# A change to a kernel

A Trainium2 kernel in raw Bass. Each change is traced through the code before it is run; then its result is given, and at the end why.

## The inputs

From the reference program:

~~~python
D_MODEL = 1024
BATCH = 1
SEQ = 1024
DEPTH = 1
DEC_BATCH = 8
DEC_SEQ = 8
PAST_LEN = 2048
PAGE_SIZE = 128
MIX_WIDTH = D_MODEL
DA_WIDTH = MIX_WIDTH // 2
DA_HEAD_DIM = 64
DA_HEADS = DA_WIDTH // (2 * DA_HEAD_DIM)
HG_WIDTH = MIX_WIDTH - DA_WIDTH
HG_EXPAND = 128
HG_HEADS = HG_WIDTH // HG_EXPAND
HG_DV = HG_WIDTH // HG_HEADS
HG_CHUNK = 64
Q_BLOCK = 128
N_GROUPS = 4
EXPERTS_PER_GROUP = 4
N_EXPERTS = N_GROUPS * EXPERTS_PER_GROUP
TOP_K_INNER = 2
EXPERT_FF = D_MODEL // 4
IN_COLS = 3 * DA_WIDTH + 4 * HG_WIDTH
EPS = 1e-6
NEG_INF = -1e30
kernel_name = "hymba_diffattn_hgrn2_hiermoe_step"
~~~

The reference program's inputs, by name, type and shape:

~~~text
x_prompt: float32 [1, 1024, 1024]
x_sample: float32 [8, 8, 1024]
cache_k: float32 [1, 160, 128, 4, 128]
cache_v: float32 [1, 160, 128, 4, 128]
state_hgrn: float32 [1, 8, 4, 128, 128]
page_table: int32 [8, 16]
norm1_w: float32 [1, 1024]
w_in: float32 [1, 1024, 3584]
q_norm_w: float32 [1, 64]
k_norm_w: float32 [1, 64]
lambda_q1: float32 [1, 64]
lambda_k1: float32 [1, 64]
lambda_q2: float32 [1, 64]
lambda_k2: float32 [1, 64]
subln_w: float32 [1, 128]
hg_lb: float32 [2, 512]
hg_norm_w: float32 [1, 128]
w_out: float32 [1, 1024, 1024]
norm2_w: float32 [1, 1024]
w_router_grp: float32 [1, 1024, 4]
b_router_grp: float32 [1, 4]
w_router_exp: float32 [1, 1024, 16]
b_router_exp: float32 [1, 16]
w_gate: float32 [1, 16, 1024, 256]
w_up: float32 [1, 16, 1024, 256]
w_down: float32 [1, 16, 256, 1024]
~~~

## The kernel

This version passes the check below. Parts that the changes do not touch are left out, as marked.

~~~python
from contextlib import ExitStack
import concourse.bass as bass
from concourse import mybir
F32 = mybir.dt.float32
I32 = mybir.dt.int32
U8 = mybir.dt.uint8
ALU = mybir.AluOpType
ACT = mybir.ActivationFunctionType
AX = mybir.AxisListType
D = 1024
KD = D // 128
SEQ = 1024
NT = SEQ // 128
DB, DS = 8, 8
NS = DB * DS
TOK = SEQ + NS
TILES = NT + 1
GROUPS = [(0, 384), (384, 384), (768, 320)]
HEADS = 4
PAGE = 128
PAGES = 16
PG = 4
# ... lines 23 to 28 stand in the diff
NEG = -1e30
LAM_INIT = 0.2
# ... lines 31 to 34 left out
class Steps:
    def __init__(self, eng, sem):
        self.eng, self.sem, self.n, self.turn, self.per = eng, sem, 0, 0, 0
    def __call__(self, ins):
        ins.then_inc(self.sem, 1)
        self.n += 1
    def wait(self):
        self.eng.wait_ge(self.sem, self.turn * self.per + self.n)
    def begin(self, turn, per):
        self.turn, self.per, self.start = turn, per, self.n
    def end(self, turns):
        assert self.n - self.start == self.per, (self.n - self.start, self.per)
        self.n = self.start + turns * self.per
        self.turn, self.per = 0, 0
def rows(t):
    return 128 if t < NT else NS
def cols(t):
    return slice(t * 128, t * 128 + rows(t))
def build(nc, a, out):
    with ExitStack() as ctx:
        m = Named()
        sb = lambda n, s, dt=F32: ctx.enter_context(nc.sbuf_tensor(n, s, dt))
        m.ident = sb("ident", [128, 128])
        m.ones = sb("ones", [128, 128])
# ... lines 59 to 62 left out
        m.n2w = sb("n2w", [128, KD])
# ... lines 64 to 69 left out
        m.lb1 = sb("lb1", [128, HEADS])
        m.mixT = sb("mixT", [128, KD, TOK])
# ... lines 72 to 77 stand in the diff
        hgrn_phase(nc, a, out, m)
# ... lines 79 to 90 stand in the diff
                                                 act_func_set_id=LN_EXP_SET, ins=[], outs=[]))
def column(v, n):
    return v.rearrange("(p o) -> p o", o=1)
def norm_phase(nc, a, m):
    with ExitStack() as ctx:
        sb, sem = scope(nc, ctx)
        xb = sb("n_xb", [128, 2, D])
        junk = sb("n_junk", [128, D])
# ... lines 99 to 106 left out
        hs = sb("n_hs", [128, HEADS])
        x_in = [sem("n_x_in0"), sem("n_x_in1")]
        w_in = sem("n_w_in")
# ... lines 110 to 112 left out
        pool_step = sem("n_pool_step")
        transposed = sem("n_transposed")
# ... lines 115 to 120 stand in the diff
                 (m.n2w[:, :], a.norm2_w[0, :].rearrange("(c p) -> p c", p=128)),
                 (m.qw[0:64, :], column(a.q_norm_w[0, :], 64)),
# ... lines 123 to 131 left out
        def _(pool):
            step = Steps(pool, pool_step)
            for t, v in ((m.ident, 0.0), (m.ones, 1.0 / 128), (m.halves, 0.0), (m.causal, 0.0), (m.eps, EPS)):
                step(pool.memset(t[:, :], v))
            step(pool.memset(m.coef[:, 0:1], 1.0))
            step(pool.memset(m.qbd[:, :, :, :], 0.0))
            step.wait()
            step(pool.affine_select(out=m.ident[:, :], in_=m.ident[:, :], compare_op=ALU.not_equal, fill=1.0,
                                    base=0, pattern=[[-1, 128]], channel_multiplier=1))
            step(pool.affine_select(out=m.causal[:, :], in_=m.causal[:, :], compare_op=ALU.is_ge, fill=NEG,
                                    base=0, pattern=[[-1, 128]], channel_multiplier=1))
            step.wait()
            step(pool.memset(m.halves[0:64, 0:64], 1.0 / 64))
            step.wait()
            step(pool.memset(m.halves[64:128, 64:128], 1.0 / 64))
            step.wait()
        POOL_ALL = 11
        @block.sync
        def _(sp):
            def load(t, u, free):
                if free is not None:
                    sp.wait_ge(xs_ready, free)
                n = 128 if not isinstance(t, int) or t < NT else NS
                src = xp[t, :, :] if n == 128 else a.x_sample.rearrange("b t d -> (b t) d")
                sp.dma_start(xb[0:n, u, :], src).then_inc(x_in[u], 16)
            load(0, 0, None)
            load(1, 1, None)
            with nc.allow_non_contiguous_dma("small weight vectors"):
                for dst, src in SMALL:
                    sp.dma_start(dst, src).then_inc(w_in, 16)
            with sp.Fori(1, NT // 2) as j:
                for u in range(2):
                    load(j * 2 + u, u, j * 2 + u - 1)
            load(NT, 0, NT - 1)
# ... lines 166 to 249 left out
def attention_phase(nc, a, out, m):
    w_in_d = a.w_in[0, :, :].rearrange("(k p) c -> p k c", p=128)
    with ExitStack() as ctx:
        sb, sem = scope(nc, ctx)
# ... lines 254 to 267 left out
        w_in = [sem(f"a_w_in{n}") for n in "qkv"]
# ... lines 269 to 276 left out
        stored = sem("a_stored")
        saved = sem("a_saved")
        scored, max_ready, exp_done = sem("a_scored"), sem("a_max_ready"), sem("a_exp_done")
        a_ready, at_done, at_ready, av_done = sem("a_a_ready"), sem("a_at_done"), sem("a_at_ready"), sem("a_av_done")
# ... lines 281 to 286 stand in the diff
        def _(sp):
            kp = out.k_prompt[0, 0, :, :, :].rearrange("(t p) h e -> h p t e", p=128)
# ... lines 289 to 291 left out
            sp.sem_inc(stored, 1)
            with sp.Fori(0, HEADS) as h:
                for n, w in enumerate((wq, wk, wv)):
                    sp.wait_ge(projected[n] if n < 2 else v8_done, h + 1)
                    sp.dma_start(w[:, :, :], w_in_d[:, :, bass.ds(h * 128 + n * 512, 128)]).then_inc(w_in[n], 16)
                sp.wait_ge(v_ready, h + 1)
                sp.dma_start(vp[h, :, :, :], v[:, 0:NT, :]).then_inc(stored, 16)
                sp.dma_start(vs[h, :, :], v[0:NS, NT, :]).then_inc(stored, 16)
                sp.wait_ge(kt_ready, h + 1)
                sp.dma_start(kp[h, :, :, :], kt[:, 0:NT, :]).then_inc(stored, 16)
                sp.dma_start(ks[h, :, :], kt[0:NS, NT, :]).then_inc(stored, 16)
# ... lines 303 to 308 stand in the diff
                for mm in range(2):
                    o = m.qbd[64 * mm:64 * mm + 64, h, :, 8 * mm:8 * mm + 8]
                    i = qT[64 * mm:64 * mm + 64, SEQ:TOK].rearrange("p (b t) -> p b t", b=DB)
                    pool.tensor_copy(o, i).then_inc(saved, 1)
                    pool.wait_ge(saved, h * 3 + mm + 1 + 1)
                pool.wait_ge(k_ready, h + 1)
                pool.tensor_copy(m.kS[:, h, :], kT[:, SEQ:TOK]).then_inc(saved, 1)
                pool.wait_ge(saved, h * 3 + 3 + 1)
        @block.tensor
        def _(pe):
# ... lines 319 to 336 left out
            with pe.Fori(0, HEADS) as h:
# ... lines 338 to 358 left out
                def score(i):
                    L = (i + 1) * 128
# ... lines 361 to 390 left out
        def _(act):
# ... lines 392 to 394 left out
            with act.Fori(0, HEADS) as h:
# ... lines 396 to 409 left out
                def exps(i):
                    L = (i + 1) * 128
# ... lines 412 to 416 left out
                for i in range(NT):
                    act.wait_ge(at_done, h * NT + i + 1 + 1)
                    L = (i + 1) * 128
# ... lines 420 to 436 left out
        def _(dve):
            step = Steps(dve, dve_step)
            dve.sem_inc(head_done, 1)
            with dve.Fori(0, HEADS) as h:
# ... lines 441 to 456 left out
                def maxes(i):
                    L = (i + 1) * 128
# ... lines 459 to 466 left out
                for i in range(NT):
                    L = (i + 1) * 128
# ... lines 469 to 484 left out
def hgrn_phase(nc, a, out, m):
# ... lines 486 to 488 left out
    ORDER = ("f", "q", "v", "g")
    FIRST = {"q": 1536, "f": 2048, "v": 2560, "g": 3072}
    with ExitStack() as ctx:
        sb, sem = scope(nc, ctx)
# ... lines 493 to 501 left out
        sg, q, g, f, kk, lf, b, eb, qe, kd, oT, so, ro = (sb(f"h_{n}", [128, TOK]) for n in (
            "sg", "q", "g", "f", "kk", "lf", "b", "eb", "qe", "kd", "oT", "so", "ro"))
        E = sb("h_E", [128, 2, TOK])
        X = sb("h_X", [128, 2, TOK])
# ... lines 506 to 509 left out
        S = sb("h_S", [128, NT + 1, 128])
# ... lines 511 to 513 left out
        w_in = {n: sem(f"h_w_in_{n}") for n in ORDER}
# ... lines 515 to 517 left out
        s_in, stored = sem("h_s_in"), sem("h_stored")
# ... lines 519 to 527 left out
            "at_zero", "o_done", "o_squared", "o_meaned", "o_read", "ro_ready", "head_done"))
# ... lines 529 to 534 stand in the diff
            c = 1 << lv
            wd = TOK if lv < SAMPLE_LEVELS else SEQ
            x = t[:, 0:wd].rearrange("p (n two c) -> p n two c", two=2, c=c)
            n = wd // (2 * c)
            return x[:, :, 0, :], x[:, :, 1, :], x[:, :, 0, c - 1:c].to_broadcast([128, n, c])
        @block.sync
        def _(sp):
            state = a.state_hgrn[0, :, :, :, :].rearrange("b h k v -> h k b v")
            new = out.hgrn_sample[0, :, :, :, :].rearrange("b h k v -> h k b v")
            sp.sem_inc(stored, 1)
            with sp.Fori(0, HEADS) as h:
                for n in ORDER:
                    sp.wait_ge(v8_done if n == "v" else projected[n], h + 1)
                    sp.dma_start(w[n][:, :, :], w_in_d[:, :, bass.ds(h * 128 + FIRST[n], 128)]).then_inc(w_in[n], 16)
                sp.wait_ge(head_done, h + 1)
                sp.dma_start(Ss[:, :, :], state[h, :, :, :]).then_inc(s_in, 16)
                sp.wait_ge(s_ready, h * 2 + 2)
                sp.dma_start(out.hgrn_prompt[0, 0, h, :, :], S[:, NT, :]).then_inc(stored, 16)
                sp.dma_start(new[h, :, :, :], Sn[:, :, :]).then_inc(stored, 16)
# ... lines 554 to 559 stand in the diff
            pool.memset(keep[:, :], 1.0).then_inc(iota_done, 1)
            pool.wait_ge(iota_done, 4)
            pool.memset(keep[:, 0:SEQ].rearrange("p (n c) -> p n c", c=128)[:, :, 0:1], 0.0).then_inc(iota_done, 1)
            pool.memset(keep[:, SEQ:TOK].rearrange("p (n c) -> p n c", c=DS)[:, :, 0:1], 0.0).then_inc(iota_done, 1)
            with pool.Fori(0, HEADS) as h:
                pool.wait_ge(o_done, h + 1)
                pool.sem_inc(gate_pool, 1)
# ... lines 567 to 572 left out
                for lv in range(LEVELS):
# ... lines 574 to 577 left out
                    ke, _, _ = halves(kk, lv)
                    _, qo, _ = halves(q, lv)
                    ee, eo, _ = halves(E[:, u, :], lv)
                    xe, xo, _ = halves(X[:, u, :], lv)
# ... lines 582 to 584 left out
        def _(pe):
# ... lines 586 to 807 left out
def decode_phase(nc, a, out, m):
    KEYS = PAGES * PAGE
    with ExitStack() as ctx:
        sb, sem = scope(nc, ctx)
        pt = sb("d_pt", [1, DB * PAGES], I32)
# ... lines 813 to 816 left out
        KT = sb("d_KT", [128, 2, HEADS, PG * PAGE])
# ... lines 818 to 852 left out
        block = ctx.enter_context(nc.Block())
# ... lines 854 to 858 left out
        def requests(eng, unit):
            unit(0, 0, None)
            with eng.Fori(0, DB // 2 - 1) as i:
# ... lines 862 to 864 left out
        @block.sync
        def _(sp):
            sp.dma_start(pt[:, :], a.page_table.rearrange("(o b) n -> o (b n)", o=1)).then_inc(pt_in, 16)
            sp.wait_ge(pt_in, 16)
# ... lines 869 to 877 stand in the diff
                        if j == 0 and g == 0 and not early:
                            sp.wait_ge(av_done, b - 1)
                            sp.sem_inc(gate, 1)
                        sp.dma_start(K[:, s, j, :], kc[page, :, :]).then_inc(k_in[s], 16)
                        sp.dma_start(V[:, u, g * PG + j, :], vc[page, :, :]).then_inc(v_in[u], 16)
                sp.dma_start(Vn[:, u, :], out.v_sample[0, b, :, :, :].rearrange("t h e -> t (h e)")).then_inc(v_in[u], 16)
            load(0, 0, True)
            load(1, 1, True)
# ... lines 886 to 889 left out
        def _(pool):
            pool.memset(pat0[:, :], 0.0).then_inc(iota_done, 1)
            pool.memset(pat1[:, :], 0.0).then_inc(iota_done, 1)
            pool.iota(pr[:, :], [[0, 1]], base=0, channel_multiplier=1).then_inc(iota_done, 1)
            pool.iota(tk[:, :], [[1, DS]], base=0, channel_multiplier=0).then_inc(iota_done, 1)
            pool.wait_ge(iota_done, 4)
            for p, base in ((pat0, 0), (pat1, -DS)):
                v = p[:, :].rearrange("p (h t) -> p h t", h=HEADS)
                pool.affine_select(out=v, in_=v, compare_op=ALU.not_equal, fill=1.0, base=base,
                                   pattern=[[-32, HEADS], [-1, DS]], channel_multiplier=1).then_inc(iota_done, 1)
        @block.tensor
        def _(pe):
            def scores(b, u, first):
                for g in range(NPG):
                    pe.wait_ge(k_in[g % 2], (b * 2 + g // 2 + 1) * PG * 16)
                    for h in range(HEADS):
# ... lines 906 to 909 left out
                        for j in range(PG):
                            ins = pe.transpose(m.ps[:, 4 + h % 2, j * 128:j * 128 + 128],
# ... lines 912 to 1032 left out
def mix_phase(nc, a, m):
    NR = NG + NE
    with ExitStack() as ctx:
        sb, sem = scope(nc, ctx)
        wo = sb("m_wo", [128, KD, D])
        wr = sb("m_wr", [128, KD, NR])
        br = sb("m_br", [128, NR])
        xb = sb("m_xb", [128, 2, D])
        hs = sb("m_hs", [128, 2, D])
        ss = sb("m_ss", [128, 2])
        LG = sb("m_LG", [128, TILES, NR])
        place = sb("m_place", [128, TILES, EG])
# ... lines 1045 to 1050 stand in the diff
        mixed, h_ready, squared, hs_ready, transposed, evacuated, routed, logits = (sem(f"m_{n}") for n in (
# ... lines 1052 to 1057 stand in the diff
        wrg = a.w_router_grp[0, :, :].rearrange("(k p) n -> p k n", p=128)
# ... lines 1059 to 1065 stand in the diff
                src = xp[t, :, :] if t < NT else a.x_sample.rearrange("b t d -> (b t) d")
                sp.dma_start(xb[0:n, u, :], src).then_inc(x_in[u], 16)
                if t == 0:
                    for n in range(2):
                        sp.dma_start(wo[:, :, n * 512:n * 512 + 512], wo_d[:, :, n * 512:n * 512 + 512]).then_inc(wo_in[n], 16)
                    with nc.allow_non_contiguous_dma("small router weights"):
                        sp.dma_start(wr[:, :, 0:NG], wrg).then_inc(wr_in, 16)
# ... lines 1073 to 1083 stand in the diff
                u, n = t % 2, rows(t)
                for b in range(2):
                    if t == 0:
                        pe.wait_ge(wo_in[b], 16)
                    if t >= 2:
                        pe.wait_ge(h_ready, 2 * (t - 2) + b + 1)
                    for k in range(KD):
                        ins = pe.matmul(m.ps[0:n, 2 * u + b, :], m.mixT[:, k, cols(t)], wo[:, k, b * 512:b * 512 + 512],
                                        start=(k == 0), stop=(k == KD - 1))
                    ins.then_inc(mixed, 1)
            def route(t):
                u, n = t % 2, rows(t)
                pe.wait_ge(hs_ready, t + 1)
                for b in range(2):
                    if t >= 1:
                        pe.wait_ge(evacuated, 2 * (t - 1) + b + 1)
                    for c in range(4):
                        k = 4 * b + c
                        ins = pe.transpose(m.ps[:, 4 + b, c * 128:c * 128 + n], hs[0:n, u, k * 128:k * 128 + 128],
                                           m.ident[0:n, 0:n])
                    ins.then_inc(transposed, 1)
# ... lines 1105 to 1108 left out
                    pe.wait_ge(logits, t - 1)
                for k in range(KD):
# ... lines 1111 to 1121 stand in the diff
            step = Steps(act, act_step)
            for t in range(TILES):
                u, n = t % 2, rows(t)
# ... lines 1125 to 1130 stand in the diff
                step.wait()
                step(act.activation(ss[0:n, u:u + 1], ss[0:n, u:u + 1], ACT.Exp, scale=-0.5))
                step.wait()
                act.activation(hs[0:n, u, :], m.Y[0:n, t, :], ACT.Copy, scale=ss[0:n, u:u + 1]).then_inc(hs_ready, 1)
# ... lines 1135 to 1137 left out
            act.activation(w2[:, :], w2[:, :], ACT.Exp).then_inc(exp2_done, 1)
        @block.vector
        def _(dve):
            step = Steps(dve, dve_step)
            def add_x(t):
                u, n = t % 2, rows(t)
                dve.wait_ge(x_in[u], (t // 2 + 1) * 16)
                for b in range(2):
# ... lines 1146 to 1152 stand in the diff
                if t + 1 < TILES:
                    add_x(t + 1)
                for b in range(2):
                    dve.wait_ge(transposed, 2 * t + b + 1)
                    i = m.ps[:, 4 + b, :].rearrange("p (c n) -> p c n", c=4)[:, :, 0:n]
                    wn = m.n2w[:, 4 * b:4 * b + 4].unsqueeze(2).to_broadcast([128, 4, n])
                    dve.tensor_tensor(m.xT[:, 4 * b:4 * b + 4, cols(t)], i, wn, ALU.mult).then_inc(evacuated, 1)
# ... lines 1160 to 1162 left out
                dve.tensor_tensor(LG[0:n, t, :], m.ps[0:n, 6 + u, 0:NR], br[0:n, :], ALU.add).then_inc(logits, 1)
            dve.wait_ge(logits, TILES)
            wide = lambda x: x[:, :].unsqueeze(2).to_broadcast([128, TILES, EG])
            def do(ins):
                step(ins)
                step.wait()
# ... lines 1169 to 1182 left out
            do(dve.tensor_tensor(t16[:, :, :, :], E4, ohg[:, :, :].unsqueeze(3).to_broadcast([128, TILES, NG, EG]), ALU.mult))
            do(dve.tensor_reduce(es[:, :, :], t16[:, :, :, :].rearrange("p t g e -> p t e g"), AX.X, ALU.add))
            first_max(oh1, es[:, :, :], v1)
            do(dve.scalar_tensor_tensor(es[:, :, :], oh1[:, :, :], -BIG, es[:, :, :], ALU.mult, ALU.add))
            first_max(oh2, es[:, :, :], v2)
            do(dve.tensor_tensor(w2[:, :], v2[:, :], v1[:, :], ALU.subtract))
            dve.sem_inc(v_diff, 1)
# ... lines 1190 to 1287 stand in the diff
_OUTS = [("y_prompt", (1, SEQ, D)), ("y_sample", (DB, DS, D)), ("k_prompt", (1, 1, SEQ, HEADS, 128)),
         ("v_prompt", (1, 1, SEQ, HEADS, 128)), ("hgrn_prompt", (1, 1, HEADS, 128, 128)),
# ... lines 1290 to 1301 left out
    for name, shape in _OUTS:
# ... lines 1303 to 1306 left out
~~~

## The check

Each version is built for the chip and then run in the instruction-level simulator with its race detector on. The run must end, and the outputs must be finite and agree with the reference within bounds. A version can fail by a data race, a semaphore race, a deadlock, NaN or inf, wrong values, a read of memory that it has not written, or a refusal by the build. The simulator fills memory that was never written with NaN and refuses most reads of bytes that still belong to an earlier tile.

## Change 1, to the kernel above

~~~diff
--- before.py
+++ after.py
@@ -23,6 +23,9 @@
 NPG = PAGES // PG
 NE, NG, EG = 16, 4, 4
 FF = 256
+TOP = 2
+SLOTS = (TOP * 1088 - NE) // 128 + NE
+RING = 3
 LEVELS = 7
 SAMPLE_LEVELS = 3
 EPS = 1e-6
@@ -72,6 +75,9 @@
         m.xT = sb("xT", [128, KD, TOK])
         m.qbd = sb("qbd", [128, HEADS, DB, 32])
         m.kS = sb("kS", [128, HEADS, NS])
+        m.hn_rows = nc.dram_tensor("hn_rows", (TOK, D), F32, kind="Internal").ap()
+        m.slot_rows = nc.dram_tensor("slot_rows", (SLOTS * 128, 1), F32, kind="Internal").ap()
+        m.expert_rows = nc.dram_tensor("expert_rows", (SLOTS * 128, D), F32, kind="Internal").ap()
         m.ps = ctx.enter_context(nc.psum_tensor("ps", [128, 8, 512], F32))
         norm_phase(nc, a, m)
         attention_phase(nc, a, out, m)
@@ -79,12 +85,24 @@
         decode_phase(nc, a, out, m)
         with ExitStack() as late:
             m.Y = late.enter_context(nc.sbuf_tensor("Y", [128, TILES, D], F32))
-            m.gates = late.enter_context(nc.sbuf_tensor("gates", [128, TILES, NE], F32))
+            sb = lambda n, s, dt=F32: late.enter_context(nc.sbuf_tensor(n, s, dt))
+            m.w1 = sb("w1", [128, TILES])
+            m.w2 = sb("w2", [128, TILES])
+            m.pos1 = sb("pos1", [128, TILES], I32)
+            m.pos2 = sb("pos2", [128, TILES], I32)
+            m.slot_tok = sb("slot_tok", [128, SLOTS], I32)
+            m.tile_expert = sb("tile_expert", [1, SLOTS], I32)
+            m.tile_ring = sb("tile_ring", [1, SLOTS], I32)
+            m.cum = sb("cum", [1, NE], I32)
             mix_phase(nc, a, m)
             moe_phase(nc, a, out, m)
 def scope(nc, ctx):
     sb = lambda n, s, dt=F32: ctx.enter_context(nc.sbuf_tensor(n, s, dt))
-    sem = lambda n: ctx.enter_context(nc.semaphore(n))
+    made = []
+    def sem(n):
+        made.append(ctx.enter_context(nc.semaphore(n)))
+        return made[-1]
+    sem.made = made
     return sb, sem
 def load_ln_exp(nc, act):
     act.add_instruction(mybir.InstLoadActFuncSet(name=nc.get_next_instruction_name(), engine=mybir.EngineType.Activation,
@@ -115,6 +133,7 @@
         evacuated = sem("n_evacuated")
         small = sem("n_small")
         small_exp = sem("n_small_exp")
+        m.old_sems = sem.made
         block = ctx.enter_context(nc.Block())
         xp = a.x_prompt[0, :, :].rearrange("(t p) d -> t p d", p=128)
         SMALL = [(m.n1w[:, :], a.norm1_w[0, :].rearrange("(c p) -> p c", p=128)),
@@ -281,6 +300,7 @@
         o_squared, o_meaned, o_read, ro_ready = (sem(n) for n in ("a_o_squared", "a_o_meaned", "a_o_read", "a_ro_ready"))
         head_done = sem("a_head_done")
         act_step, dve_step = sem("a_act_step"), sem("a_dve_step")
+        old_sems, m.old_sems = m.old_sems, sem.made
         block = ctx.enter_context(nc.Block())
         flat = m.ps[:, :, :].rearrange("p b n -> p (b n)")
         @block.sync
@@ -303,6 +323,8 @@
             sp.wait_ge(stored, 64 * HEADS + 1)
         @block.gpsimd
         def _(pool):
+            for s in old_sems:
+                pool.sem_clear(s)
             pool.sem_inc(saved, 1)
             with pool.Fori(0, HEADS) as h:
                 pool.wait_ge(q_ready, h + 1)
@@ -529,6 +551,7 @@
         gate, gate_pool = sem("h_gate"), sem("h_gate_pool")
         mixed = sem("h_mixed")
         iota_done, setup_step, dve_step = sem("h_iota_done"), sem("h_setup_step"), sem("h_dve_step")
+        old_sems, m.old_sems = m.old_sems, sem.made
         block = ctx.enter_context(nc.Block())
         flat = m.ps[:, :, :].rearrange("p b n -> p (b n)")
         def halves(t, lv):
@@ -554,6 +577,8 @@
             sp.wait_ge(stored, 32 * HEADS + 1)
         @block.gpsimd
         def _(pool):
+            for s in old_sems:
+                pool.sem_clear(s)
             pool.iota(si[:, :], [[0, 128]], base=0, channel_multiplier=1).then_inc(iota_done, 1)
             pool.iota(ti[:, :], [[1, 128]], base=0, channel_multiplier=0).then_inc(iota_done, 1)
             pool.memset(S[:, 0, :], 0.0).then_inc(iota_done, 1)
@@ -869,9 +894,10 @@
             def load(b, u, early):
                 for g in range(NPG):
                     s = g % 2
-                    for j in range(PG):
-                        page = sp.value_load(pt[0:1, bass.ds(b * PAGES + g * PG + j, 1)], min_val=0,
-                                             max_val=a.cache_k.shape[1] - 1)
+                    _, pages = nc.values_load_multi_w_load_instructions(
+                        pt[0:1, bass.ds(b * PAGES + g * PG, PG)], engines=[mybir.EngineType.SP], min_val=0,
+                        max_val=a.cache_k.shape[1] - 1)
+                    for j, page in enumerate(pages):
                         if j == 0 and (not early or b * NPG + g >= 2):
                             sp.wait_ge(k_used, b * NPG + g - 1)
                             sp.sem_inc(gate, 1)
@@ -1045,6 +1071,21 @@
         gm, gz, tm, v1, v2, w1, w2 = (sb(f"m_{n}", [128, TILES]) for n in ("gm", "gz", "tm", "v1", "v2", "w1", "w2"))
         t4, ohg, oh1, oh2, es, ge = (sb(f"m_{n}", [128, TILES, EG]) for n in ("t4", "ohg", "oh1", "oh2", "es", "ge"))
         t16 = sb("m_t16", [128, TILES, NG, EG])
+        sel1, sel2, sel, pos = (sb(f"m_{n}", [128, TILES, NE]) for n in ("sel1", "sel2", "sel", "pos"))
+        pre = sb("m_pre", [128, TILES + 1, NE])
+        before = sb("m_before", [128, 128])
+        valid = sb("m_valid", [128, TILES])
+        tokf = sb("m_tokf", [128, TILES])
+        zero = sb("m_zero", [SLOTS, 128])
+        one16 = sb("m_one16", [128, NE])
+        cnt, tl, cumf, base = (sb(f"m_{n}", [128, NE]) for n in ("cnt", "tl", "cumf", "base"))
+        cnti, tli = sb("m_cnti", [128, NE], I32), sb("m_tli", [128, NE], I32)
+        posf = sb("m_posf", [128, 2, TILES])
+        tilef = sb("m_tilef", [1, SLOTS])
+        over = sb("m_over", [1, SLOTS, NE])
+        ef = sb("m_ef", [1, SLOTS])
+        third = sb("m_third", [1, SLOTS], I32)
+        rows_t = sb("m_rows_t", [SLOTS, 128])
         wo_in = [sem("m_wo_in0"), sem("m_wo_in1")]
         wr_in = sem("m_wr_in")
         x_in = [sem("m_x_in0"), sem("m_x_in1")]
@@ -1052,6 +1093,9 @@
             "mixed", "h_ready", "squared", "hs_ready", "transposed", "evacuated", "routed", "logits"))
         act_step, dve_step, pool_step = sem("m_act_step"), sem("m_dve_step"), sem("m_pool_step")
         shifted, exp_done, v_diff, exp2_done = (sem(f"m_{n}") for n in ("shifted", "exp_done", "v_diff", "exp2_done"))
+        hn_stored = [sem("m_hn_stored0"), sem("m_hn_stored1")]
+        zeroed, scattered, rows_in = (sem(f"m_{n}") for n in ("zeroed", "scattered", "rows_in"))
+        sel_ready, counted, pos_ready, rows_done = (sem(f"m_{n}") for n in ("sel_ready", "counted", "pos_ready", "rows_done"))
         block = ctx.enter_context(nc.Block())
         wo_d = a.w_out[0, :, :].rearrange("(k p) n -> p k n", p=128)
         xp = a.x_prompt[0, :, :].rearrange("(t p) d -> t p d", p=128)
@@ -1059,7 +1103,12 @@
         wre = a.w_router_exp[0, :, :].rearrange("(k p) n -> p k n", p=128)
         @block.sync
         def _(sp):
+            def store(t):
+                sp.wait_ge(hs_ready, t + 1)
+                sp.dma_start(m.hn_rows[t * 128:t * 128 + rows(t), :], hs[0:rows(t), t % 2, :]).then_inc(hn_stored[t % 2], 16)
             for t in range(TILES):
+                if t >= 2:
+                    store(t - 2)
                 u, n = t % 2, rows(t)
                 if t >= 2:
                     sp.wait_ge(h_ready, 2 * (t - 1))
@@ -1073,11 +1122,41 @@
                         sp.dma_start(wr[:, :, NG:NR], wre).then_inc(wr_in, 16)
                         sp.dma_start(br[:, 0:NG], a.b_router_grp[0, :].partition_broadcast(128)).then_inc(wr_in, 16)
                         sp.dma_start(br[:, NG:NR], a.b_router_exp[0, :].partition_broadcast(128)).then_inc(wr_in, 16)
+            store(TILES - 2)
+            store(TILES - 1)
+            sp.wait_ge(scattered, 16 * 2 * TILES)
+            sp.dma_start(rows_t[:, :], m.slot_rows.rearrange("(i p) o -> i (p o)", p=128)).then_inc(rows_in, 16)
+            sp.wait_ge(hn_stored[0], 16 * (TILES // 2 + 1))
+            sp.wait_ge(hn_stored[1], 16 * (TILES // 2))
         @block.gpsimd
         def _(pool):
-            pool.memset(LG[:, :, :], 0.0).then_inc(pool_step, 1)
+            step = Steps(pool, pool_step)
+            def do(ins):
+                step(ins)
+                step.wait()
+            do(pool.memset(LG[:, :, :], 0.0))
             for e in range(EG):
-                pool.memset(place[:, :, e:e + 1], float(EG - e)).then_inc(pool_step, 1)
+                do(pool.memset(place[:, :, e:e + 1], float(EG - e)))
+            do(pool.memset(before[:, :], 0.0))
+            do(pool.affine_select(out=before[:, :], in_=before[:, :], compare_op=ALU.is_ge, fill=1.0,
+                                  base=0, pattern=[[-1, 128]], channel_multiplier=1))
+            do(pool.memset(valid[:, :], 1.0))
+            do(pool.memset(valid[NS:128, NT:TILES], 0.0))
+            do(pool.memset(pre[:, 0, :], 0.0))
+            do(pool.memset(one16[:, :], 1.0))
+            do(pool.memset(zero[:, :], 0.0))
+            pool.dma_start(m.slot_rows.rearrange("(i p) o -> i (p o)", p=128), zero[:, :]).then_inc(zeroed, 16)
+            do(pool.iota(tokf[:, :], [[128, TILES]], base=0, channel_multiplier=1, allow_small_or_imprecise_dtypes=True))
+            do(pool.iota(tilef[:, :], [[1, SLOTS]], base=0, channel_multiplier=0, allow_small_or_imprecise_dtypes=True))
+            pool.wait_ge(zeroed, 16)
+            pool.wait_ge(pos_ready, 1)
+            for p in (m.pos1, m.pos2):
+                for t in range(TILES):
+                    n = rows(t)
+                    pool.indirect_dma_start(m.slot_rows, bass.IndirectOffsetOnAxis(ap=p[0:n, t:t + 1], axis=0),
+                                            tokf[0:n, t:t + 1], None).then_inc(scattered, 16)
+            pool.wait_ge(scattered, 16 * 2 * TILES)
+        POOL_ALL = EG + 10
         @block.tensor
         def _(pe):
             def project(t):
@@ -1111,11 +1190,21 @@
                     ins = pe.matmul(m.ps[0:n, 6 + u, 0:NR], m.xT[:, k, cols(t)], wr[:, k, :],
                                     start=(k == 0), stop=(k == KD - 1))
                 ins.then_inc(routed, 1)
+            def count():
+                pe.wait_ge(sel_ready, 1)
+                s = sel[:, :, :].rearrange("p t e -> p (t e)")
+                pe.matmul(m.ps[:, 0, 0:TILES * NE], before[:, :], s, start=True, stop=True)
+                pe.matmul(m.ps[:, 1, 0:TILES * NE], m.ones[:, :], s, start=True, stop=True).then_inc(counted, 1)
+            def turn_rows():
+                pe.wait_ge(rows_in, 16)
+                pe.transpose(m.ps[:, 2, 0:SLOTS], rows_t[:, :], m.ident[0:SLOTS, 0:SLOTS]).then_inc(rows_done, 1)
             project(0)
             for t in range(TILES):
                 if t + 1 < TILES:
                     project(t + 1)
                 route(t)
+            count()
+            turn_rows()
         @block.scalar
         def _(act):
             load_ln_exp(nc, act)
@@ -1125,6 +1214,7 @@
                 act.wait_ge(h_ready, 2 * t + 2)
                 if t >= 2:
                     act.wait_ge(transposed, 2 * (t - 1))
+                    act.wait_ge(hn_stored[u], 16 * (t // 2))
                 step(act.activation(hs[0:n, u, :], m.Y[0:n, t, :], ACT.Square, accum_out=ss[0:n, u:u + 1]))
                 step.wait()
                 step(act.activation(ss[0:n, u:u + 1], ss[0:n, u:u + 1], ACT.Ln, scale=1.0 / D, bias=m.eps[0:n, :]))
@@ -1146,7 +1236,7 @@
                     dve.wait_ge(mixed, 2 * t + b + 1)
                     c = slice(b * 512, b * 512 + 512)
                     dve.tensor_tensor(m.Y[0:n, t, c], m.ps[0:n, 2 * u + b, :], xb[0:n, u, c], ALU.add).then_inc(h_ready, 1)
-            dve.wait_ge(pool_step, 1 + EG)
+            dve.wait_ge(pool_step, POOL_ALL)
             add_x(0)
             for t in range(TILES):
                 u, n = t % 2, rows(t)
@@ -1190,98 +1280,267 @@
             dve.wait_ge(exp2_done, 1)
             do(dve.tensor_scalar(w1[:, :], w2[:, :], 1.0, None, ALU.add))
             do(dve.reciprocal(w1[:, :], w1[:, :]))
-            do(dve.tensor_tensor(w1[:, :], w1[:, :], gz[:, :], ALU.mult))
-            do(dve.tensor_tensor(w2[:, :], w2[:, :], w1[:, :], ALU.mult))
-            do(dve.tensor_tensor(oh1[:, :, :], oh1[:, :, :], wide(w1), ALU.mult))
-            do(dve.tensor_tensor(oh2[:, :, :], oh2[:, :, :], wide(w2), ALU.mult))
-            do(dve.tensor_tensor(ge[:, :, :], oh1[:, :, :], oh2[:, :, :], ALU.add))
-            do(dve.tensor_tensor(m.gates[:, :, :].rearrange("p t (g e) -> p t g e", g=NG),
-                                 ge[:, :, :].unsqueeze(2).to_broadcast([128, TILES, NG, EG]),
-                                 ohg[:, :, :].unsqueeze(3).to_broadcast([128, TILES, NG, EG]), ALU.mult))
+            do(dve.tensor_tensor(m.w1[:, :], w1[:, :], gz[:, :], ALU.mult))
+            do(dve.tensor_tensor(m.w2[:, :], w2[:, :], m.w1[:, :], ALU.mult))
+            ohg4 = ohg[:, :, :].unsqueeze(3).to_broadcast([128, TILES, NG, EG])
+            for s, oh in ((sel1, oh1), (sel2, oh2)):
+                do(dve.tensor_tensor(s[:, :, :].rearrange("p t (g e) -> p t g e", g=NG), ohg4,
+                                     oh[:, :, :].unsqueeze(2).to_broadcast([128, TILES, NG, EG]), ALU.mult))
+            do(dve.tensor_tensor(sel[:, :, :], sel1[:, :, :], sel2[:, :, :], ALU.add))
+            do(dve.tensor_tensor(sel[:, :, :], sel[:, :, :], valid[:, :].unsqueeze(2).to_broadcast([128, TILES, NE]), ALU.mult))
+            dve.sem_inc(sel_ready, 1)
+            dve.wait_ge(counted, 1)
+            for t in range(TILES):
+                do(dve.scalar_tensor_tensor(pre[:, t + 1, :], m.ps[:, 1, t * NE:t * NE + NE], 128.0, pre[:, t, :],
+                                            ALU.mult, ALU.add))
+            do(dve.tensor_scalar(cnti[:, :], pre[:, TILES, :], 127.0, None, ALU.add))
+            do(dve.tensor_scalar(tli[:, :], cnti[:, :], 7, None, ALU.logical_shift_right))
+            do(dve.tensor_copy(tl[:, :], tli[:, :]))
+            do(dve.tensor_tensor_scan(cumf[:, :], one16[:, :], tl[:, :], 0.0, ALU.mult, ALU.add))
+            do(dve.tensor_tensor(base[:, :], cumf[:, :], tl[:, :], ALU.subtract))
+            do(dve.tensor_scalar(base[:, :], base[:, :], 128.0, None, ALU.mult))
+            do(dve.tensor_tensor(pos[:, :, :], m.ps[:, 0, 0:TILES * NE].rearrange("p (t e) -> p t e", e=NE),
+                                 pre[:, 0:TILES, :], ALU.add))
+            do(dve.tensor_tensor(pos[:, :, :], pos[:, :, :], base[:, :].unsqueeze(1).to_broadcast([128, TILES, NE]), ALU.add))
+            for n, (s, p) in enumerate(((sel1, m.pos1), (sel2, m.pos2))):
+                do(dve.tensor_tensor(s[:, :, :], s[:, :, :], pos[:, :, :], ALU.mult))
+                do(dve.tensor_reduce(posf[:, n, :], s[:, :, :], AX.X, ALU.add))
+                do(dve.tensor_copy(p[:, :], posf[:, n, :]))
+            dve.sem_inc(pos_ready, 1)
+            do(dve.tensor_copy(m.cum[:, :], cumf[0:1, :]))
+            do(dve.tensor_tensor(over[:, :, :], tilef[:, :].unsqueeze(2).to_broadcast([1, SLOTS, NE]),
+                                 cumf[0:1, :].unsqueeze(1).to_broadcast([1, SLOTS, NE]), ALU.is_ge))
+            do(dve.tensor_reduce(ef[:, :], over[:, :, :], AX.X, ALU.add))
+            do(dve.tensor_scalar(ef[:, :], ef[:, :], float(NE - 1), None, ALU.min))
+            do(dve.tensor_copy(m.tile_expert[:, :], ef[:, :]))
+            do(dve.tensor_scalar(third[:, :], ef[:, :], 11.0, None, ALU.mult))
+            do(dve.tensor_scalar(third[:, :], third[:, :], 5, None, ALU.logical_shift_right))
+            do(dve.scalar_tensor_tensor(m.tile_ring[:, :], third[:, :], -3.0, ef[:, :], ALU.mult, ALU.add))
+            dve.wait_ge(rows_done, 1)
+            do(dve.tensor_copy(m.slot_tok[:, :], m.ps[:, 2, 0:SLOTS]))
 def moe_phase(nc, a, out, m):
     FC = FF // 128
+    EW = KD * 2 * FF
     with ExitStack() as ctx:
         sb, sem = scope(nc, ctx)
-        wg = sb("e_wg", [128, 2, KD, FF])
-        wu = sb("e_wu", [128, 2, KD, FF])
-        wd = sb("e_wd", [128, 2, FC, D])
-        sg = sb("e_sg", [128, 512])
-        hT = sb("e_hT", [128, FC, TOK])
-        w_in = [sem("e_w_in0"), sem("e_w_in1")]
-        up_done, silu_done, h_ready, down_done, added, stored = (sem(f"e_{n}") for n in (
-            "up_done", "silu_done", "h_ready", "down_done", "added", "stored"))
+        ring = sb("e_ring", [128, RING * (EW + FC * D)])
+        up_w = ring[:, 0:RING * EW].rearrange("p (r k f) -> p r k f", r=RING, k=KD)
+        down_w = ring[:, RING * EW:].rearrange("p (r f n) -> p (r f) n", r=RING, f=FC)
+        up_k = ring[:, 0:RING * EW].rearrange("p (r f) -> p r f", f=2 * FF)
+        spare = m.xT[:, :, :].rearrange("p k t -> p (k t)")
+        xg = spare[:, 0:2 * D].rearrange("p (u d) -> p u d", u=2)
+        xgT = spare[:, 2 * D:4 * D].rearrange("p (u k n) -> p u k n", u=2, k=KD)
+        oE = spare[:, 4 * D:6 * D].rearrange("p (u d) -> p u d", u=2)
+        hid = sb("e_hid", [128, 2, FF])
+        sg = sb("e_sg", [128, 2, FF])
+        hT = sb("e_hT", [128, 2, FF])
+        idx = sb("e_idx", [128, 2], I32)
+        back = m.mixT[:, :, :].rearrange("p k t -> p (k t)")[:, 0:8 * D].rearrange("p (s j d) -> p s j d", s=4, j=TOP)
+        w_in = [sem(f"e_w_in{r}") for r in range(RING)]
+        w_ready, tile_done = sem("e_w_ready"), sem("e_tile_done")
+        idx_ready, x_in, x_turned, xt_ready = sem("e_idx_ready"), [sem("e_x_in0"), sem("e_x_in1")], sem("e_x_turned"), sem("e_xt_ready")
+        up_done, silu_done, hid_ready, h_turned, ht_ready = (sem(f"e_{n}") for n in (
+            "up_done", "silu_done", "hid_ready", "h_turned", "ht_ready"))
+        down_done, o_left, o_right = sem("e_down_done"), sem("e_o_left"), sem("e_o_right")
+        o_stored = [sem("e_o_stored0"), sem("e_o_stored1")]
+        back_in = [sem(f"e_back_in{s}") for s in range(4)]
+        act_gate, pool_gate = sem("e_act_gate"), sem("e_pool_gate")
+        added1, added, y_stored = sem("e_added1"), sem("e_added"), sem("e_y_stored")
         block = ctx.enter_context(nc.Block())
         wg_d = a.w_gate[0, :, :, :].rearrange("e (k p) f -> e p k f", p=128)
         wu_d = a.w_up[0, :, :, :].rearrange("e (k p) f -> e p k f", p=128)
         wd_d = a.w_down[0, :, :, :].rearrange("e (k p) n -> e p k n", p=128)
-        NU = FC * len(GROUPS)
+        orow = m.expert_rows.rearrange("(i p) d -> i p d", p=128)
         @block.sync
         def _(sp):
-            def load(e, u):
-                sp.dma_start(wg[:, u, :, :], wg_d[e, :, :, :]).then_inc(w_in[u], 16)
-                sp.dma_start(wu[:, u, :, :], wu_d[e, :, :, :]).then_inc(w_in[u], 16)
-                sp.dma_start(wd[:, u, :, :], wd_d[e, :, :, :]).then_inc(w_in[u], 16)
-            load(0, 0)
-            load(1, 1)
-            with sp.Fori(1, NE // 2) as i:
+            def load(e, r):
+                sp.dma_start(up_w[:, r, :, 0:FF], wg_d[e, :, :, :]).then_inc(w_in[r], 16)
+                sp.dma_start(up_w[:, r, :, FF:2 * FF], wu_d[e, :, :, :]).then_inc(w_in[r], 16)
+                sp.dma_start(down_w[:, FC * r:FC * r + FC, :], wd_d[e, :, :, :]).then_inc(w_in[r], 16)
+            def landed(r, turn):
+                sp.wait_ge(w_in[r], turn * 48 + 48)
+                sp.sem_inc(w_ready, 1)
+            def replace(e, r, turn):
+                tiles = sp.value_load(m.cum[0:1, bass.ds(e - RING, 1)], min_val=0, max_val=SLOTS)
+                sp.wait_ge(tile_done, tiles + 1)
+                load(e, r)
+                landed((r - 1) % RING, turn if r else turn - 1)
+            for r in range(RING):
+                load(r, r)
+            landed(0, 0)
+            landed(1, 0)
+            with sp.Fori(1, NE // RING) as j:
+                for r in range(RING):
+                    replace(j * RING + r, r, j)
+            replace(NE - 1, 0, NE // RING)
+            landed(0, NE // RING)
+        @block.gpsimd
+        def _(pool):
+            def gather(i, u, turn):
+                if turn is not None:
+                    pool.wait_ge(x_in[u], turn * 16)
+                    pool.wait_ge(x_turned, i - 1)
+                pool.tensor_copy(idx[:, u:u + 1], m.slot_tok[:, bass.ds(i, 1)]).then_inc(idx_ready, 1)
+                pool.wait_ge(idx_ready, i + 1)
+                pool.sem_inc(pool_gate, 1)
+                pool.indirect_dma_start(xg[:, u, :], None, m.hn_rows,
+                                        bass.IndirectOffsetOnAxis(ap=idx[:, u:u + 1], axis=0)).then_inc(x_in[u], 16)
+            gather(0, 0, None)
+            gather(1, 1, None)
+            with pool.Fori(1, SLOTS // 2) as j:
                 for u in range(2):
-                    sp.wait_ge(down_done, (i * 2 + u - 1) * TILES * 2)
-                    load(i * 2 + u, u)
-            sp.wait_ge(added, NE * TILES * 2 + 4)
-            sp.dma_start(out.y_prompt[0, :, :].rearrange("(t p) d -> p t d", p=128), m.Y[:, 0:NT, :]).then_inc(stored, 16)
-            sp.dma_start(out.y_sample.rearrange("b t d -> (b t) d"), m.Y[0:NS, NT, :]).then_inc(stored, 16)
-            sp.wait_ge(stored, 32)
+                    gather(j * 2 + u, u, j)
+            for u in range(2):
+                pool.wait_ge(o_stored[u], SLOTS // 2 * 16)
+            for t in range(TILES):
+                n, s = rows(t), t % 4
+                if t >= 4:
+                    pool.wait_ge(added, t - 3)
+                for j, p in enumerate((m.pos1, m.pos2)):
+                    pool.indirect_dma_start(back[0:n, s, j, :], None, m.expert_rows,
+                                            bass.IndirectOffsetOnAxis(ap=p[0:n, t:t + 1], axis=0)).then_inc(back_in[s], 16)
         @block.tensor
         def _(pe):
-            with pe.Fori(0, NE // 2) as i:
-                for u in range(2):
-                    e = i * 2 + u
-                    pe.wait_ge(w_in[u], i * 48 + 48)
-                    for n in range(NU):
-                        f, (c0, w0) = n // 3, GROUPS[n % 3]
-                        pe.wait_ge(h_ready, e * NU + n + 1)
-                        for w, b in ((wg, 2 * (n % 2)), (wu, 2 * (n % 2) + 1)):
-                            for k in range(KD):
-                                ins = pe.matmul(m.ps[:, b, 0:w0], w[:, u, k, f * 128:f * 128 + 128],
-                                                m.xT[:, k, c0:c0 + w0], start=(k == 0), stop=(k == KD - 1))
-                            ins.then_inc(up_done, 1)
-                    pe.wait_ge(h_ready, e * NU + NU + 2)
-                    for t in range(TILES):
-                        for b in range(2):
-                            pe.wait_ge(added, e * 2 * TILES + (2 * t + b + 1 if t else 4))
-                            for f in range(FC):
-                                ins = pe.matmul(m.ps[0:rows(t), 4 + 2 * (t % 2) + b, :], hT[:, f, cols(t)],
-                                                wd[:, u, f, b * 512:b * 512 + 512], start=(f == 0), stop=(f == FC - 1))
-                            ins.then_inc(down_done, 1)
+            def turn_x(i, u, turn):
+                pe.wait_ge(x_in[u], turn * 16 + 16)
+                if not (isinstance(i, int) and i == 0):
+                    pe.wait_ge(xt_ready, i)
+                for k in range(KD):
+                    ins = pe.transpose(m.ps[:, k // 4, k % 4 * 128:k % 4 * 128 + 128],
+                                       xg[:, u, k * 128:k * 128 + 128], m.ident[:, :])
+                ins.then_inc(x_turned, 1)
+            def expert_of(i):
+                e = pe.value_load(m.tile_expert[0:1, bass.ds(i, 1)], min_val=0, max_val=NE - 1)
+                r = pe.value_load(m.tile_ring[0:1, bass.ds(i, 1)], min_val=0, max_val=RING - 1)
+                return e, r
+            def up(i, u):
+                e, r = expert_of(i)
+                pe.wait_ge(xt_ready, i + 1)
+                pe.wait_ge(w_ready, e + 1)
+                for k in range(KD):
+                    ins = pe.matmul(m.ps[:, 2 + u, :], xgT[:, u, k, :], up_k[:, bass.ds(r * KD + k, 1), :].squeeze(1),
+                                    start=(k == 0), stop=(k == KD - 1))
+                ins.then_inc(up_done, 1)
+            def down(i, u):
+                r = pe.value_load(m.tile_ring[0:1, bass.ds(i, 1)], min_val=0, max_val=RING - 1)
+                pe.wait_ge(hid_ready, i + 1)
+                for f in range(FC):
+                    ins = pe.transpose(m.ps[:, 4 + u, f * 128:f * 128 + 128], hid[:, u, f * 128:f * 128 + 128], m.ident[:, :])
+                ins.then_inc(h_turned, 1)
+                pe.wait_ge(ht_ready, i + 1)
+                if not (isinstance(i, int) and i == 0):
+                    pe.wait_ge(o_left, i)
+                    pe.wait_ge(o_right, i)
+                for b in range(2):
+                    for f in range(FC):
+                        ins = pe.matmul(m.ps[:, 6 + b, :], hT[:, u, f * 128:f * 128 + 128],
+                                        down_w[:, bass.ds(r * FC + f, 1), b * 512:b * 512 + 512].squeeze(1),
+                                        start=(f == 0), stop=(f == FC - 1))
+                    ins.then_inc(tile_done if b else down_done, 1)
+            pe.sem_inc(tile_done, 1)
+            turn_x(0, 0, 0)
+            turn_x(1, 1, 0)
+            up(0, 0)
+            up(1, 1)
+            turn_x(2, 0, 1)
+            down(0, 0)
+            with pe.Fori(1, SLOTS // 2 - 1) as j:
+                turn_x(j * 2 + 1, 1, j)
+                up(j * 2, 0)
+                down(j * 2 - 1, 1)
+                turn_x(j * 2 + 2, 0, j + 1)
+                up(j * 2 + 1, 1)
+                down(j * 2, 0)
+            turn_x(SLOTS - 1, 1, SLOTS // 2 - 1)
+            up(SLOTS - 2, 0)
+            down(SLOTS - 3, 1)
+            up(SLOTS - 1, 1)
+            down(SLOTS - 2, 0)
+            down(SLOTS - 1, 1)
         @block.scalar
         def _(act):
-            with act.Fori(0, NE // 2) as i:
-                for u in range(2):
-                    e = i * 2 + u
-                    for n in range(NU):
-                        w0 = GROUPS[n % 3][1]
-                        act.wait_ge(up_done, e * 2 * NU + 2 * n + 1)
-                        act.wait_ge(h_ready, e * NU + n + 2)
-                        act.activation(sg[:, 0:w0], m.ps[:, 2 * (n % 2), 0:w0], ACT.Silu).then_inc(silu_done, 1)
+            def silu(i, u):
+                act.wait_ge(up_done, i + 1)
+                act.activation(sg[:, u, :], m.ps[:, 2 + u, 0:FF], ACT.Silu).then_inc(silu_done, 1)
+            def rest(i, u, turn):
+                act.wait_ge(h_turned, i + 1)
+                act.activation(hT[:, u, :], m.ps[:, 4 + u, 0:FF], ACT.Copy).then_inc(ht_ready, 1)
+                act.wait_ge(down_done, i + 1)
+                if not (isinstance(turn, int) and turn == 0):
+                    act.wait_ge(o_stored[u], turn * 16)
+                act.activation(oE[:, u, 0:512], m.ps[:, 6, :], ACT.Copy).then_inc(o_left, 1)
+                act.wait_ge(o_left, i + 1)
+                act.wait_ge(o_right, i + 1)
+                act.sem_inc(act_gate, 1)
+                act.dma_start(orow[i, :, :], oE[:, u, :]).then_inc(o_stored[u], 16)
+            silu(0, 0)
+            silu(1, 1)
+            rest(0, 0, 0)
+            silu(2, 0)
+            rest(1, 1, 0)
+            silu(3, 1)
+            rest(2, 0, 1)
+            with act.Fori(2, SLOTS // 2) as j:
+                silu(j * 2, 0)
+                rest(j * 2 - 1, 1, j - 1)
+                silu(j * 2 + 1, 1)
+                rest(j * 2, 0, j)
+            rest(SLOTS - 1, 1, SLOTS // 2 - 1)
+            for t in range(TILES):
+                act.wait_ge(added, t + 1)
+                dst = out.y_prompt[0, t * 128:t * 128 + 128, :] if t < NT else out.y_sample.rearrange("b t d -> (b t) d")
+                act.dma_start(dst, m.Y[0:rows(t), t, :]).then_inc(y_stored, 16)
+            act.wait_ge(y_stored, 16 * TILES)
         @block.vector
         def _(dve):
-            dve.sem_inc(h_ready, 2)
-            dve.sem_inc(added, 4)
-            with dve.Fori(0, NE // 2) as i:
-                for u in range(2):
-                    e = i * 2 + u
-                    for n in range(NU):
-                        f, (c0, w0) = n // 3, GROUPS[n % 3]
-                        dve.wait_ge(silu_done, e * NU + n + 1)
-                        dve.wait_ge(up_done, e * 2 * NU + 2 * n + 2)
-                        dve.tensor_tensor(hT[:, f, c0:c0 + w0], sg[:, 0:w0], m.ps[:, 2 * (n % 2) + 1, 0:w0],
-                                          ALU.mult).then_inc(h_ready, 1)
-                    for t in range(TILES):
-                        for b in range(2):
-                            dve.wait_ge(down_done, e * 2 * TILES + 2 * t + b + 1)
-                            y = m.Y[0:rows(t), t, b * 512:b * 512 + 512]
-                            dve.scalar_tensor_tensor(y, m.ps[0:rows(t), 4 + 2 * (t % 2) + b, :],
-                                                     m.gates[0:rows(t), t, bass.ds(e, 1)], y, ALU.mult, ALU.add).then_inc(added, 1)
+            def turn(i, u):
+                for b in range(2):
+                    if b == 0:
+                        dve.wait_ge(x_turned, i + 1)
+                    p = m.ps[:, b, :].rearrange("p (c n) -> p c n", c=4)
+                    wn = m.n2w[:, 4 * b:4 * b + 4].unsqueeze(2).to_broadcast([128, 4, 128])
+                    ins = dve.tensor_tensor(xgT[:, u, 4 * b:4 * b + 4, :], p, wn, ALU.mult)
+                ins.then_inc(xt_ready, 1)
+            def hidden(i, u):
+                dve.wait_ge(silu_done, i + 1)
+                dve.tensor_tensor(hid[:, u, :], sg[:, u, :], m.ps[:, 2 + u, FF:2 * FF], ALU.mult).then_inc(hid_ready, 1)
+            def right(i, u, turn_):
+                dve.wait_ge(tile_done, i + 2)
+                if not (isinstance(turn_, int) and turn_ == 0):
+                    dve.wait_ge(o_stored[u], turn_ * 16)
+                dve.tensor_copy(oE[:, u, 512:1024], m.ps[:, 7, :]).then_inc(o_right, 1)
+            turn(0, 0)
+            turn(1, 1)
+            hidden(0, 0)
+            hidden(1, 1)
+            turn(2, 0)
+            right(0, 0, 0)
+            turn(3, 1)
+            hidden(2, 0)
+            right(1, 1, 0)
+            turn(4, 0)
+            hidden(3, 1)
+            right(2, 0, 1)
+            with dve.Fori(2, SLOTS // 2 - 1) as j:
+                turn(j * 2 + 1, 1)
+                hidden(j * 2, 0)
+                right(j * 2 - 1, 1, j - 1)
+                turn(j * 2 + 2, 0)
+                hidden(j * 2 + 1, 1)
+                right(j * 2, 0, j)
+            turn(SLOTS - 1, 1)
+            hidden(SLOTS - 2, 0)
+            right(SLOTS - 3, 1, SLOTS // 2 - 2)
+            hidden(SLOTS - 1, 1)
+            right(SLOTS - 2, 0, SLOTS // 2 - 1)
+            right(SLOTS - 1, 1, SLOTS // 2 - 1)
+            for t in range(TILES):
+                n, s = rows(t), t % 4
+                dve.wait_ge(back_in[s], (t // 4 + 1) * 32)
+                y = m.Y[0:n, t, :]
+                dve.scalar_tensor_tensor(y, back[0:n, s, 0, :], m.w1[0:n, t:t + 1], y, ALU.mult, ALU.add).then_inc(added1, 1)
+                dve.wait_ge(added1, t + 1)
+                dve.scalar_tensor_tensor(y, back[0:n, s, 1, :], m.w2[0:n, t:t + 1], y, ALU.mult, ALU.add).then_inc(added, 1)
 _INS = ["x_prompt", "x_sample", "cache_k", "cache_v", "state_hgrn", "page_table", "norm1_w", "w_in", "q_norm_w",
         "k_norm_w", "lambda_q1", "lambda_k1", "lambda_q2", "lambda_k2", "subln_w", "hg_lb", "hg_norm_w", "w_out",
         "norm2_w", "w_router_grp", "b_router_grp", "w_router_exp", "b_router_exp", "w_gate", "w_up", "w_down"]
~~~

### Trace

1. Hunks in order.
- Constants: `TOP = 2`, `SLOTS = (TOP * 1088 - NE) // 128 + NE`, `RING = 3`.
- DRAM scratch `hn_rows`, `slot_rows` and `expert_rows`, the last two with SLOTS·128 rows.
- `gates` gives way to `w1`, `w2`, `pos1`, `pos2`, `slot_tok`, `tile_expert`, `tile_ring`, `cum`; `sem.made` lists a phase's semaphores.
- Norm, attention, hgrn: Pool runs `sem_clear` on `old_sems`.
- Decode: four page indices per multi-load.
- Mix: new buffers and semaphores, `store`, scatter into `slot_rows`, `POOL_ALL`, `count` (banks 0, 1), `turn_rows` (bank 2), an ACT wait on `hn_stored`, DVE position arithmetic.
- Moe: weight ring, gathers, banks 0 to 7, `spare` over `xT`, `back` over `mixT`.

2. SLOTS = 2160 // 128 + 16 = 32. Can the tiles exceed 32? With 2176 assignments, the sum of the ceilings is at most (2176 + 16·127) // 128 = 32. It fits.

3. The clears. `old_sems` were entered in the previous phase's ExitStack, which has closed. If the numbers are reused, Pool's clear in attention could meet `sp.sem_inc(stored, 1)` or `dve.sem_inc(head_done, 1)`, and no printed wait orders them. Whether numbers are reused is builder behaviour, and the Trainium skill does not say. This stays a possible semaphore race or refusal.

4. Decode. `pt` is read after `sp.wait_ge(pt_in, 16)`; the largest index is 7·16 + 12 + 3 = 127 of 128. The loop's waits are unchanged.

5. Pool count in mix. The `do` calls: LG 1, place 4, before 2, valid 2, pre, one16, zero 3, iotas 2, total 14 = `EG + 10`. DVE waits for all of them. PE reads `before` after `sel_ready`, which follows that wait. `valid[64:128]` starts on a quadrant.

6. `store` against ACT. SP at t=2 waits `hs_ready >= 1`; ACT at t=2 waits `hn_stored[0] >= 16`. `hs_ready` 1 needs only tile 0, so no cycle forms. At t=8 ACT waits for 64, the stores of tiles 0, 2, 4, 6. The next store on that semaphore needs ACT's own `hs_ready`, so each wait is exact. Final values 80 and 64 match five and four stores. The 1088 rows of `hn_rows` are all written.

7. `count` and `turn_rows`. Banks 0 to 3 were last read by `add_x(8)` and `add_x(7)`, whose `h_ready` leads through ACT, `routed` and `logits` to `sel_ready`. `m.ones` holds 1/128, and the factor 128.0 restores the counts. `before` is 1 where partition < column, so bank 0 counts earlier tokens in the tile. Positions are base + earlier tiles + earlier rows, unique per scatter. The scatters wait on `zeroed` and `pos_ready`; unused slots hold row 0. They address one DRAM tensor at run-time offsets with no wait between them; the rows are disjoint.

8. Integer steps. `cnti` is int32 from an exact sum; the shift by 7 gives the ceiling. `third` = (11e) >> 5: e=2 gives 0, e=3 gives 1, e=14 gives 154 >> 5 = 4, e=15 gives 5. The ring is e mod 3, matching `load`. Unused tiles get `min(..., 15)` and ring 0, where expert 15 sits.

9. Space in moe, bytes per partition. `mixT` and `xT` 34,816 each, `Y` 36,864, `ring` 3·(4096 + 2048)·4 = 73,728, `hid`, `sg`, `hT` 6,144, `qbd` 4,096, `kS` 1,024, `ident` and `ones` 1,024: 192,512, against about 212,992 usable. Other resident tiles are left out. `spare` uses 6144 and `back` 8192 of 8704 columns.

10. Weight ring. `landed` follows expert order: `replace(3, 0, 1)` lands (2, 0), `replace(4, 1, 1)` lands (0, 1), `replace(15, 0, 5)` lands (2, 4), then (0, 5); `w_ready` ends at 16. Overwrites wait `tile_done >= cum[e-3] + 1`, with the initial increment of 1.

11. Can `w_ready` stall PE? `w_ready >= e + 1` for e ≥ 2 comes inside `replace(e + 1)`, after `sp.wait_ge(tile_done, tiles + 1)` with tiles = `cum[e-2]`. So `up(i)` of expert e needs every tile of experts up to e−2 through `down`. In the loop `up(2j)` follows `down(2j-2)` and precedes `down(2j-1)`; `up(2j+1)` follows `down(2j-1)`. So `up(i)` has tiles up to i−2 done, and the wait holds when tile i−1 belongs to expert e−1 or e. It fails if expert e−1 has no tokens. The mean is 136 tokens per expert, so an empty expert is unlikely; the router inputs are left out. In the prologue `up(1, 1)` is expert 0 or 1, landed without a wait.

12. Pool's gather and `idx`. `gather(2)` waits `x_in[0] >= 16` and `x_turned >= 1` before rewriting `idx` and `xg`. The loop ends at i=31. PE's `turn_x(31, 1, 15)` waits 256, sixteen gathers.

13. Banks 0, 1 and `xgT`. `turn_x(i)` waits `xt_ready >= i`, attached only to the second DVE instruction; DVE's queue is strict FIFO. DVE `turn(i)` overwrites `xgT[:, u]`, read by `up(i-2)`, after `x_turned >= i + 1`. In the loop `turn_x(2j+1)` follows `up(2j-1)`, and `turn_x(2j+2)` follows `up(2j)`. The prologue has `turn_x(2)` after `up(0, 0)`. The Trainium skill, "TensorE: Matmul & The Clock Gate", states matmuls start and end in program order, which closes it.

14. Bank 2+u. ACT reads columns 0:256, then DVE 256:512 after `silu_done`: ordered. `up(i)` rewrites the bank after `down(i-2)`, which waited `hid_ready >= i-1`. `up(2)` follows the prologue's `down(0)`; in the tail `up(31)` follows `down(29)`. `silu(i)` rewrites `sg[:, u]` after `up_done`, behind the same `hid_ready`. `hidden(i)` rewrites `hid` after `up(i)`, hence after the transposes of `down(i-2)`.

15. Banks 4+u, 6, 7. `down(i)` transposes after `down(i-2)` waited `ht_ready`. `hT[:, u]` is rewritten after `h_turned` of tile i, behind the matmuls of i−2. Banks 6 and 7 wait `o_left` and `o_right >= i`. ACT reads bank 6 while PE writes bank 7: separate banks.

16. Is there a cycle? ACT runs `silu(2j)` before `rest(2j-1)`; PE issues `up(2j)` before `down(2j-1)`. DVE runs `turn(2j+1)`, `hidden(2j)`, `right(2j-1)`. `down(2j-1)` needs `hidden(2j-1)` and `right(2j-2)`, both earlier. `turn_x(2j+2)` needs `turn(2j+1)`, which precedes `right(2j-1)`. Prologue: `hidden(1)` needs `silu(1)`, issued before `rest(0)`; `down(0)` follows `turn_x(2)`, which on DVE needs `turn(1)` only. All can proceed.

17. `o_stored`. Tile i waits (i // 2)·16; `rest(31, 1, 15)` waits 240 and `right(29, 1, 14)` waits 224. The next store needs DVE's `o_right`, so neither wait is overtaken. Pool waits 256 on both before gathering.

18. Final combine. `back_in[s]` waits 32, 64, 96; t=4 refills slot 0 after `added >= 1`. `added1` orders the two updates of `y`. `n2w` is applied at `turn`, since `hs` was stored without it.

19. Weighing. No printed line gives a fault certain on every schedule. Possible ones, by order met: the clears of step 3, builder acceptance of the integer and register-offset operands, the empty-expert deadlock of step 11. The riskiest new access is the ring overwrite, closed by `sp.wait_ge(tile_done, tiles + 1)`. The forecast is a pass, with moderate confidence.

Verdict before the run: it passes the check (chance of passing: 52 in 100).

### Result

The version passed the check.

## Why change 1 passed

A near version failed with a data race:

~~~text
RaceCondition: Single-core race (core 0)
WRITE(e_ring) without proper synchronization with prior op READ(e_ring) which is PE instruction #3749, but this WRITE is only synchronized with PE instructions through #3748. The current op is SDMA packets on HWDGE queue of SP (qSPDynamicHW) engines 0,1,2,3,4,5,6,7,8,9,10,11,12,13,14,15 (#379 on engine 0).
Prior Instruction I-6124 :  PE Matmult out=[dt.float32@ps_set+3072:[[4096, 128], [1, 512]]] in=[dt.float32@e_ring_set:R[PE_tmp_6122][[18432, 128], [1, 512]], dt.float32@e_hT_set+256:[[512, 128], [1, 128]]] start_tensor_calc=True stop_tensor_calc=False tile_size=(128, 128) tile_position=(0, 0) 
[cut]
~~~

From that version to this one:

~~~diff
--- before.py
+++ after.py
@@ -1437,6 +1437,5 @@
                                         down_w[:, bass.ds(r * FC + f, 1), b * 512:b * 512 + 512].squeeze(1),
                                         start=(f == 0), stop=(f == FC - 1))
-                    ins.then_inc(down_done, 1)
-                pe.sem_inc(tile_done, 1)
+                    ins.then_inc(tile_done if b else down_done, 1)
             pe.sem_inc(tile_done, 1)
             turn_x(0, 0, 0)
@@ -1467,5 +1466,5 @@
                 act.wait_ge(h_turned, i + 1)
                 act.activation(hT[:, u, :], m.ps[:, 4 + u, 0:FF], ACT.Copy).then_inc(ht_ready, 1)
-                act.wait_ge(down_done, 2 * i + 1)
+                act.wait_ge(down_done, i + 1)
                 if not (isinstance(turn, int) and turn == 0):
                     act.wait_ge(o_stored[u], turn * 16)
@@ -1507,5 +1506,5 @@
                 dve.tensor_tensor(hid[:, u, :], sg[:, u, :], m.ps[:, 2 + u, FF:2 * FF], ALU.mult).then_inc(hid_ready, 1)
             def right(i, u, turn_):
-                dve.wait_ge(down_done, 2 * i + 2)
+                dve.wait_ge(tile_done, i + 2)
                 if not (isinstance(turn_, int) and turn_ == 0):
                     dve.wait_ge(o_stored[u], turn_ * 16)
~~~

The riskiest place is the refill of `ring`. SP overwrites slot r for expert e after `sp.wait_ge(tile_done, tiles + 1)`, with `tiles` = `cum[e - RING]`, so `tile_done` has to mean that the down matmuls have finished reading `down_w`. In this version `ins.then_inc(tile_done if b else down_done, 1)` attaches the increment to the last matmul of each tile.

The rule comes from the Trainium skill, "PSUM — Partial Sum Buffer": a sequencer instruction waits only until earlier instructions are dispatched, while an increment attached to an engine instruction fires on its completion. That page also states that matmuls complete in program order, so this increment covers all four down matmuls and the earlier `up` reads.

The near version ended `down` with a standalone `pe.sem_inc(tile_done, 1)`, which could fire with matmuls in flight. The message matches: an SP DMA write to `e_ring` was ordered only through PE #3748, which leaves out the read of it at #3749. I-6124 reads `e_ring` and `e_hT` and writes at `ps_set+3072`, which is 6·512, bank 6, with start set: the first down matmul of a tile.

The `pe.sem_inc(tile_done, 1)` before `turn_x(0, 0, 0)` remains and is harmless, since it only seeds the count. The two changed waits follow the recount: `down_done` now rises once per tile, and tile i leaves `tile_done` at i + 2.

On a chip. No chip run of this version is shown, and a pass in the simulator leaves that open.

The trace in hindsight. Steps 10 and 19 named the ring refill and its wait, but never checked that the increment is attached to the matmul, the fact that separates the two versions. Step 1 is false in listing norm among the phases where Pool runs `sem_clear`: the norm hunk only sets `m.old_sems = sem.made`, and the clears stand in attention and hgrn. Step 11 is false for e = 15: there is no `replace(16)`, and `w_ready` reaches 16 in the final `landed(0, NE // RING)`, behind the wait on `cum[12]`. The run settles, for these inputs in the simulator, the clears of step 3, the builder's acceptance of the operands and the stall of step 11; an input that leaves an expert empty is not run. Step 3 rested on unknown builder behaviour, step 9 on left-out tiles, step 11 on a guess about routing.

To carry over. When a DMA refills a weight slot behind a semaphore that counts PE progress, check the incrementing line as well as the wait: it should be a `then_inc` on the last matmul that reads the slot or on a later one, not a standalone `sem_inc` issued after it with no covering wait or explicit drain between.
